# A change to a kernel

A Trainium2 kernel in Tile. Each change is traced through the code before it is run; then its result is given, and at the end why.

## The inputs

From the reference program:

~~~python
D_MODEL = 1024
BATCH = 1
SEQ = 512
DEPTH = 2
RWKV_WIDTH = D_MODEL // 2
RWKV_HEAD_DIM = 64
RWKV_HEADS = RWKV_WIDTH // RWKV_HEAD_DIM
W_LORA = 64
A_LORA = 64
G_LORA = 128
RWKV_PROJ = 3 * RWKV_WIDTH + W_LORA + A_LORA + G_LORA
RWKV_NORM_EPS = 64e-5
POOL_WINDOWS = (2, 4, 8, 16)
POOL_GROUPS = len(POOL_WINDOWS)
POOL_WIDTH = D_MODEL // 2
POOL_GROUP_DIM = POOL_WIDTH // POOL_GROUPS
EVEN_PROJ = RWKV_PROJ + POOL_WIDTH
CONV_CHANNELS = D_MODEL // 2
CONV_WIDTH = 31
RET_WIDTH = D_MODEL // 2
RET_HEAD_DIM = 64
RET_HEADS = RET_WIDTH // RET_HEAD_DIM
RET_CHUNK = 128
ROPE_BASE = 10000.0
ODD_PROJ = 2 * CONV_CHANNELS + 4 * RET_WIDTH
MIX_WIDTH = D_MODEL
MOE_GROUPS = 4
EXPERTS_PER_GROUP = 8
N_EXPERTS = MOE_GROUPS * EXPERTS_PER_GROUP
TOP_K_IN_GROUP = 2
D_EXPERT = 128
ALPHA = (2.0 * DEPTH) ** 0.25
BETA = (8.0 * DEPTH) ** -0.25
LN_EPS = 1e-5
kernel_name = "hybrid_rwkv7_pool_conformer_retention_hmoe"
_first_inputs = setup_inputs
~~~

## The kernel

This version passes the check below. Parts that the changes do not touch are left out, as marked.

~~~python
import math
from contextlib import ExitStack
import concourse.bass as bass
import concourse.tile as tile
from concourse import mybir
from concourse.masks import make_identity
from concourse._compat import with_exitstack
F32 = mybir.dt.float32
F32R = mybir.dt.float32r
BF16 = mybir.dt.bfloat16
I32 = mybir.dt.int32
AF = mybir.ActivationFunctionType
OP = mybir.AluOpType
AX = mybir.AxisListType
PSUM = bass.MemoryType.PSUM
DRAM = bass.MemoryType.DRAM
D = 1024
S = 512
NT = S // 128
KT = D // 128
ALPHA = 4.0 ** 0.25
LN_EPS = 1e-5
# ... lines 23 to 25 left out
class Flow:
# ... lines 27 to 29 left out
        self.free = {e: 0.0 for e in ("PE", "V", "A", "G", "D")}
# ... lines 31 to 33 left out
        self.columns, self.warm = {}, {0: False}
        self.pe, self.V, self.A, self.G, self.D = (
            Flow.Engine(self, n, e) for n, e in (("PE", nc.tensor), ("V", nc.vector), ("A", nc.scalar), ("G", nc.gpsimd),
                                                 ("D", nc.sync)))
# ... lines 38 to 69 left out
    def note(self, e, op, args, kw, r):
# ... lines 71 to 79 left out
        if k not in self.made:
            n, ring = self.enter(out.tensor)
            bufs = out.tensor.bufs or out.tensor.tag_meta.bufs
# ... lines 83 to 89 left out
        self.free[d] = t1
# ... lines 91 to 119 left out
        t, s = self.made.get(v.tensor.name, (0.0, "D"))
# ... lines 121 to 208 left out
class Kernel:
    def __init__(self, ctx, tc, a, out, dbg=None):
        self.ctx, self.tc, self.nc, self.a, self.out, self.dbg = ctx, tc, tc.nc, a, out, dbg or {}
    def mark(self, label):
        if "marks" in self.dbg:
            self.dbg["marks"].append((int(self.nc.get_next_instruction_name().split("-")[1]), label))
# ... lines 215 to 217 left out
    def setup(self):
        nc, a = self.nc, self.a
        cp = self.ctx.enter_context(self.tc.tile_pool(name="cp", bufs=1))
# ... lines 221 to 224 left out
        self.nhalf = cp.tile([128, 1], F32, name="nhalf")
# ... lines 226 to 230 left out
        self.xp = self.ctx.enter_context(self.tc.tile_pool(name="xp", bufs=1))
# ... lines 232 to 235 left out
    def split(self, hi, lo, src, eng=None):
        nc = self.nc
        nc.scalar.copy(hi, src)
        (eng or nc.vector).tensor_tensor(lo, src, hi.bitcast(F32), op=OP.subtract)
    def mixer0(self):
        nc, tc, a = self.nc, self.tc, self.a
        flow = self.flow = Flow(nc)
        V, G, A, PE = flow.V, flow.G, flow.A, flow.pe
        mm = PE.matmul
        H2 = (0, 64)
        ctx = ExitStack()
        with ctx:
            enter = ctx.enter_context
            sp = enter(tc.tile_pool(name="m0", bufs=1))
            wp = enter(tc.tile_pool(name="w0", bufs=2))
            rp = enter(tc.tile_pool(name="r0", bufs=1))
# ... lines 252 to 255 left out
            pi = enter(tc.tile_pool(name="pi", bufs=2, space=PSUM))
            py = enter(tc.tile_pool(name="py", bufs=1, space=PSUM))
# ... lines 258 to 274 left out
            def fetch(n):
                if n < len(items):
                    w, r0, nk, c0, m = items[n]
                    raws[n] = wp.tile([128, nk, m], F32, name="wr")
                    flow.D.dma_start(raws[n], w[128 * r0:128 * (r0 + nk), c0:c0 + m].rearrange("(k p) c -> p k c", p=128))
# ... lines 280 to 293 left out
            flow.made[self.x.tensor.name] = 2.5, "D"
# ... lines 295 to 298 left out
            w0, a0, kk, ka, rk, lb, psc = (vec[:, 14 + 4 * i:18 + 4 * i] for i in range(7))
# ... lines 300 to 386 left out
            def evacuate():
                n, begun = -1, set()
                for job in jobs:
                    if not isinstance(job, int):
                        for t, h in tokens(job[2]):
# ... lines 392 to 394 left out
                            xs = self.x[:, t, 512 * h:512 * h + 512]
# ... lines 396 to 437 left out
            def small(lhsT, rhs):
                return product((lhsT, rhs), [S], lambda ps: mm(ps, lhsT, rhs, start=True, stop=True), "A")
# ... lines 440 to 444 left out
            def prep():
                for i in range(4):
                    ci = slice(128 * i, 128 * i + 128)
# ... lines 448 to 532 left out
            def pair(shape):
# ... lines 534 to 544 left out
                    by = d["by"] = dp.tile([128, 2, 4, 2, 64], F32, name="by")
# ... lines 546 to 744 left out
            def heads():
                for i in range(4):
# ... lines 747 to 759 left out
                    rs = rp.tile([128, 2, 4], F32, name="rs")
# ... lines 761 to 827 left out
    def mixer1(self):
        nc, tc, a, x = self.nc, self.tc, self.a, self.x
        flow = self.flow = Flow(nc)
        V, G, A, PE = flow.V, flow.G, flow.A, flow.pe
        mm = PE.matmul
        ctx = ExitStack()
        with ctx:
            enter = ctx.enter_context
            wp = enter(tc.tile_pool(name="w1", bufs=2))
            bp = enter(tc.tile_pool(name="b1", bufs=2))
            sp = enter(tc.tile_pool(name="m1", bufs=1))
# ... lines 839 to 852 left out
            def fetch(n):
                if n < len(jobs):
                    w, r, nk, cols = shapes[jobs[n][0]](jobs[n][1])
                    raws[n] = wp.tile([128, nk, sum(m for _, m in cols)], F32, name="wr")
                    c0 = 0
                    for c, m in cols:
                        flow.D.dma_start(raws[n][:, :, c0:c0 + m],
                                         w[128 * r:128 * (r + nk), c:c + m].rearrange("(k p) c -> p k c", p=128))
                        c0 += m
            fetch(0)
# ... lines 863 to 868 left out
            fetch(1)
            rows = sp.tile([128, 2, D], F32, name="rows", tag="sgr")
            for i, n in enumerate(("ln_ffn_g", "ln_ffn_b")):
                nc.sync.dma_start(rows[:, i], a[n][0].unsqueeze(0).to_broadcast([128, D]))
# ... lines 873 to 886 left out
            bank = lambda pool, shape, name: flow.take(pool, [128] + shape, name, 2)
            def weights():
                for n in range(len(jobs)):
                    if n >= 2:
                        yield from wait(("wdone", n - 2))
                    raw = raws.pop(n)
                    hi = wp.tile(list(raw.shape), F32R, name="wh")
                    lo = wp.tile(list(raw.shape), F32R, name="wl")
                    cuts = [slice(0, raw.shape[1] // 2), slice(raw.shape[1] // 2, raw.shape[1])]
# ... lines 896 to 901 left out
                        (V if e == "V" else G).tensor_tensor(lo[:, k], raw[:, k], hi[:, k].bitcast(F32), op=OP.subtract)
                    halved[n] = hi, lo
                    done.add(("w", n))
                    fetch(n + 2)
            def join(t):
                xs = x[:, t, :]
                st = bp.tile([128, 2, 6], F32, name=f"jst{t}", bufs=1)
                for h in range(2):
                    yield "V", (xs,)
                    V.bn_stats(st[:, h, :], xs[:, 512 * h:512 * h + 512])
                mv = bp.tile([128, 2], F32, name=f"jmv{t}", bufs=1)
                V.bn_aggr(mv, st.rearrange("p a b -> p (a b)"))
                rs = bp.tile([128, 1], F32, name=f"jrs{t}", bufs=1)
                V.tensor_scalar(rs, mv[:, 1:2], LN_EPS, None, op0=OP.add)
                yield "G", (rs,)
                G.tensor_tensor(rs, rs, self.nhalf, op=OP.pow)
                yield "V", (rs,)
                nm = bp.tile([128, 1], F32, name=f"jnm{t}", bufs=1)
                V.scalar_tensor_tensor(nm, mv[:, 0:1], -1.0, rs, op0=OP.mult, op1=OP.mult)
                yield "A", (nm,)
                A.activation(xs, xs, AF.Identity, scale=rs, bias=nm)
                for g in range(2):
                    ps, room = yield from bank(pt, [4, 128], "pt")
                    yield "PE", (xs,)
# ... lines 926 to 928 left out
                    xf = bp.tile([128, 4, 128], F32, name="xf")
                    e = "V" if g else "A"
                    yield e, (ps,)
                    for k in range(4):
# ... lines 933 to 935 left out
                        else:
                            A.activation(xf[:, k], ps[:, k], AF.Identity, scale=lfg[:, c:c + 1], bias=lfb[:, c:c + 1])
                    flow.give(room)
                    ts = slice(128 * t, 128 * t + 128)
# ... lines 940 to 947 left out
            def affine():
                yield from wait("xT")
                for t in range(NT):
                    for i, op in enumerate((OP.mult, OP.add)):
                        yield "G", (x, rows)
                        G.tensor_tensor(x[:, t, :], x[:, t, :], rows[:, i], op=op)
# ... lines 954 to 974 left out
            def unit(parts, n=S):
# ... lines 976 to 979 left out
                for k, (lhs, rhs) in enumerate(parts):
# ... lines 981 to 984 left out
                    for p, q in ((0, 0), (0, 1), (1, 0)):
                        mm(ps, lhs[p], rhs[q], start=k == 0 and p + q == 0, stop=k == len(parts) - 1 and p == 1)
                done.add(("unit", k0))
            def dense():
                wts = {}
                for n, (what, i) in enumerate(jobs):
                    yield from wait(("w", n))
                    wt = halved.pop(n)
                    if what == "qkv":
                        for t in range(NT):
                            yield from wait(("xT", t))
                            ts = slice(128 * t, 128 * t + 128)
                            yield from unit([([q[k // 4][:, k % 4, ts] for q in xT], [w[:, k, :] for w in wt]) for k in range(KT)], 256)
                    elif what in ("conv", "gr"):
                        yield from wait("xT")
                        for j in range(2):
                            yield from unit([([w[:, k, 128 * j:128 * j + 128] for w in wt], [q[k // 4][:, k % 4, :] for q in xT])
                                             for k in range(KT)])
                        if (what, i) == ("gr", 1):
                            done.add("x^T")
                    elif what == "oc":
                        for t in range(NT):
                            yield from wait("mc")
                            ts = slice(128 * t, 128 * t + 128)
# ... lines 1009 to 1021 left out
            def rotate(ps, dst, t):
                src = ps.rearrange("p (h j e) -> p h j e", h=4, j=2)
                d4 = dst.rearrange("p (h j e) -> p h j e", h=4, j=2)
                cosb = cs[:, t, 0].unsqueeze(1).to_broadcast([128, 4, 32])
                sinb = cs[:, t, 1].unsqueeze(1).to_broadcast([128, 4, 32])
                tmp = bp.tile([128, 4, 2, 32], F32, name="rot")
                yield "V", (ps,)
                for j in range(2):
                    V.tensor_tensor(d4[:, :, j], src[:, :, j], cosb, op=OP.mult)
                    V.tensor_tensor(tmp[:, :, j], src[:, :, 1 - j], sinb, op=OP.mult)
                yield "G", (tmp,)
                G.tensor_tensor(d4[:, :, 0], d4[:, :, 0], tmp[:, :, 0], op=OP.subtract)
                G.tensor_tensor(d4[:, :, 1], d4[:, :, 1], tmp[:, :, 1], op=OP.add)
            def evacuate():
                n = 0
                for what, i in jobs:
                    if what == "or" and not i:
                        continue
                    for j in range({"qkv": 4, "conv": 2, "gr": 2, "oc": 4, "or": 8}[what]):
                        yield from wait(("unit", n))
                        ps = units[n]
                        if what == "qkv":
                            dst = qkv[j][:, i // 2, 256 * (i % 2):256 * (i % 2) + 256]
                            if i >= 4:
                                yield "A", (ps,)
                                A.copy(dst, ps)
                                if i == 5:
                                    done.add(("qkv", j))
                            else:
                                yield from rotate(ps, dst, j)
                        elif what == "conv":
                            if not j:
# ... lines 1054 to 1056 left out
                                u = us[i] = bp.tile([128, 30 + S], F32, name="u")
# ... lines 1058 to 1071 left out
                        else:
# ... lines 1073 to 1075 left out
                            xs = x[:, t, 512 * h:512 * h + 512]
                            V.scalar_tensor_tensor(xs, xs, ALPHA if what == "oc" else 1.0, ps, op0=OP.mult, op1=OP.add)
# ... lines 1078 to 1081 left out
            def conv_norm():
                yield from wait(*(("conv", i) for i in range(4)))
                for t in range(NT):
                    ts = slice(128 * t, 128 * t + 128)
# ... lines 1086 to 1090 left out
                    st = bp.tile([128, 6], F32, name="cst")
                    V.bn_stats(st, ps)
                    mv = bp.tile([128, 2], F32, name="cmv")
                    V.bn_aggr(mv, st)
                    rs = bp.tile([128, 1], F32, name="crs")
                    V.tensor_scalar(rs, mv[:, 1:2], LN_EPS, None, op0=OP.add)
                    yield "G", (rs,)
                    G.tensor_tensor(rs, rs, self.nhalf, op=OP.pow)
                    yield "V", (rs,)
                    cn = bp.tile([128, 4, 128], F32, name="cn")
                    V.tensor_scalar(cn.rearrange("p i c -> p (i c)"), ps, mv[:, 0:1], rs, op0=OP.subtract, op1=OP.mult)
                    flow.give(room)
                    ps, room = yield from bank(pt, [4, 128], "pt")
                    yield "PE", (cn,)
                    for i in range(4):
                        PE.transpose(ps[:, i], cn[:, i], self.ident)
                    yield "A", (ps,)
                    for i in range(4):
                        A.activation(acc[i][:, ts], ps[:, i], AF.Silu, scale=clg[:, i:i + 1], bias=clb[:, i:i + 1])
# ... lines 1110 to 1117 left out
                    (V if e == "V" else G).tensor_tensor(mc[1][:, i], acc[i], mc[0][:, i].bitcast(F32), op=OP.subtract)
                done.add("mc")
            def retention():
                R = None
                dmh = dm.rearrange("p (i g) t -> p g i t", g=2)
                for n in range(NT):
                    yield from wait(("qkv", n))
                    q, k, v = (qkv[n][:, j] for j in range(3))
                    qT = bp.tile([128, 4, 128], F32, name="qT")
                    kT = bp.tile([128, 4, 128], F32, name="kT")
# ... lines 1128 to 1133 left out
                    if n:
                        yield "V", (ps,)
                        qx = bp.tile([128, 4, 128], F32, name="qx")
# ... lines 1137 to 1145 left out
                    if n < NT - 1:
                        yield "G", (k,)
                        kz = bp.tile([128, 8, 64], F32, name="kz")
                        G.tensor_tensor(kz, k.rearrange("p (h d) -> p h d", h=8),
                                        ze[:, 0:8].unsqueeze(2).to_broadcast([128, 8, 64]), op=OP.mult)
# ... lines 1151 to 1154 left out
                    for i in range(4):
                        for g in range(2):
                            b = 64 * g
                            mm(pss[g][0][:, i], kT[b:b + 64, i], qT[b:b + 64, i], start=True, stop=True)
                    scs = []
                    for g in range(2):
                        yield "V", (pss[g][0],)
                        sc = bp.tile([128, 4, 128], F32, name="sc")
# ... lines 1163 to 1166 left out
                    for g in range(2):
# ... lines 1168 to 1171 left out
                        for i in range(4):
                            h = 2 * i + g
                            mm(pr[:, i], scs[g][:, i], v[:, 64 * h:64 * h + 64], start=True, stop=not n)
                            if n:
                                mm(pr[:, i], qx[b:b + 64, i], R[b:b + 64, i], start=False, stop=True)
                    if n < NT - 1:
                        pk, room = yield from bank(ps_, [4, 64], "ps")
                        yield "PE", (kz, v)
                        for h in range(8):
                            b = 64 * (h % 2)
                            mm(pk[b:b + 64, h // 2], kz[:, h], v[:, 64 * h:64 * h + 64], start=True, stop=True)
                        yield "V", (pk,)
                        Rn = bp.tile([128, 4, 64], F32, name="R")
# ... lines 1185 to 1193 left out
                    st = bp.tile([128, 8, 6], F32, name="rst")
                    mv = bp.tile([128, 8, 2], F32, name="rmv")
# ... lines 1196 to 1202 left out
                    rs = bp.tile([128, 8], F32, name="rrs")
                    V.tensor_scalar(rs, mv[:, :, 1], LN_EPS, None, op0=OP.add)
                    yield "G", (rs,)
                    G.tensor_tensor(rs, rs, self.nhalf.to_broadcast([128, 8]), op=OP.pow)
                    rn[n] = bp.tile([128, 4, 2, 64], F32, name="rn")
                    for g in range(2):
                        yield "V", (prs[g], mv)
                        V.tensor_tensor(rn[n][:, :, g], prs[g], mv[:, 4 * g:4 * g + 4, 0].unsqueeze(2).to_broadcast([128, 4, 64]),
                                        op=OP.subtract)
                    yield "V", (rn[n], rs)
                    V.tensor_tensor(rn[n], rn[n], rs.rearrange("p (g i) -> p i g", g=2).unsqueeze(3).to_broadcast([128, 4, 2, 64]),
                                    op=OP.mult)
                    done.add(("ret", n))
            def ret_norm():
                for n in range(NT):
# ... lines 1218 to 1220 left out
                    ts = slice(128 * n, 128 * n + 128)
# ... lines 1222 to 1227 left out
                    yr = bp.tile([128, 4, 128], F32, name="yr", bufs=1)
                    for i in range(4):
                        A.activation(yr[:, i], ps[:, i], AF.Identity, scale=gng[:, i:i + 1], bias=gnb[:, i:i + 1])
# ... lines 1231 to 1233 left out
                    mr[n] = [bp.tile([128, 4, 128], F32R, name=f"mr{j}") for j in range(2)]
# ... lines 1235 to 1239 left out
            def room(pool, name):
                def take(shape):
                    t, r = yield from bank(pool, shape, name)
                    return t, lambda: flow.give(r)
                return take
            begin = self.start(1, flow, bp, room(pt, "pt"), room(ps_, "ps"))
            flow.run([*(join(t) for t in range(NT)), *begin, ret_norm(), conv_norm(), retention(), evacuate(), kernels(), taps((0, 2)), taps((1, 3)), weights(),
                      affine(), dense()])
    def moments(self, pool, x):
# ... lines 1249 to 1254 left out
        rs = pool.tile([128, 1], F32, name="lrs")
        nc.vector.tensor_scalar(rs, mv[:, 1:2], LN_EPS, None, op0=OP.add)
        nc.gpsimd.tensor_tensor(rs, rs, self.nhalf, op=OP.pow)
        return mv[:, 0:1], rs
    def layer_norm(self, pool, x, g, b):
        mu, rs = self.moments(pool, x)
        self.nc.vector.scalar_tensor_tensor(x, x, mu, g, op0=OP.subtract, op1=OP.mult)
        self.nc.vector.scalar_tensor_tensor(x, x, rs, b, op0=OP.mult, op1=OP.add)
    def load_expert(self, L, e, tiles, dma):
        w13, w2 = tiles
        if isinstance(e, int):
            w1_, w3_, w2_ = (self.a[n][L, e] for n in ("e_w1", "e_w3", "e_w2"))
        else:
            w1_, w3_, w2_ = (self.a[n][L, bass.ds(e, 1)].rearrange("o p f -> (o p) f") for n in ("e_w1", "e_w3", "e_w2"))
        dma(w13[:, :, 0, :], w1_.rearrange("(k p) f -> p k f", p=128))
        dma(w13[:, :, 1, :], w3_.rearrange("(k p) f -> p k f", p=128))
        dma(w2, w2_)
        return tiles
    def start(self, L, flow, pool, turn, sums):
        a, x = self.a, self.x
        V, G, A, PE = flow.V, flow.G, flow.A, flow.pe
        mm = PE.matmul
        st = self.begun = {}
        done, wait = flow.done, flow.wait
        def ready():
            yield from wait("room")
            st["xt"] = self.xp.tile([128, 2, KT, 128], F32, name="x1")
            w13 = self.xp.tile([128, KT, 2, 128], F32, name="x2")
            rest = self.xp.tile([128, 2 * D], F32, name="x3")
            at = D
            def part(n):
                nonlocal at
                at += n
                return rest[:, at - n:at]
            rw = st["rw"] = part(KT * 36).rearrange("p (k e) -> p k e", e=36)
            rb = part(36)
            st["gc"], st["bc"] = gc, bc = part(KT), part(KT)
            st["ri"] = part(116)
            st["tri"] = part(256)
            st["dv"] = part(2 * NT).rearrange("p (t w) -> p t w", w=2)
            flow.D.dma_start(rest[:, D:at], a["c_moe"][L])
            st["lg"] = part(NT * 36).rearrange("p (t e) -> p t e", e=36)
            st["rc"] = rc = part(2 * 36).rearrange("p (j e) -> p j e", e=36)
            st["first"] = w13, rest[:, :D]
            ps, give = yield from sums([2, 36])
            yield "PE", (rw, bc)
            for k in range(KT):
                mm(ps[:, 0], bc[:, k:k + 1].to_broadcast([128, 128]), rw[:, k, :], start=k == 0, stop=k == KT - 1)
            yield "G", (rw,)
            G.tensor_tensor(rw, rw, gc.unsqueeze(2).to_broadcast([128, KT, 36]), op=OP.mult)
            yield "PE", (rw,)
            for k in range(KT):
                mm(ps[:, 1], self.ones.to_broadcast([128, 128]), rw[:, k, :], start=k == 0, stop=k == KT - 1)
# ... lines 1308 to 1312 left out
        def norms(t):
            yield from wait(("x", t))
            xs = x[:, t, :]
            ms = pool.tile([128, 2, 6], F32, name=f"lst{t}")
            for h in range(2):
                yield "V", (xs,)
                V.bn_stats(ms[:, h, :], xs[:, 512 * h:512 * h + 512])
            mv = pool.tile([128, 2], F32, name=f"lmv{t}")
            V.bn_aggr(mv, ms.rearrange("p a b -> p (a b)"))
            rs = pool.tile([128, 1], F32, name=f"lrs{t}")
            V.tensor_scalar(rs, mv[:, 1:2], LN_EPS, None, op0=OP.add)
            yield "G", (rs,)
            G.tensor_tensor(rs, rs, self.nhalf, op=OP.pow)
            st["mv", t], st["rs", t] = mv, rs
            done.add(("mv", t))
            yield "V", (rs,)
            nm = pool.tile([128, 1], F32, name=f"lnm{t}")
            V.scalar_tensor_tensor(nm, mv[:, 0:1], -1.0, rs, op0=OP.mult, op1=OP.mult)
            yield from wait(("turned", t))
            yield "A", (nm,)
            A.activation(xs, xs, AF.Identity, scale=rs, bias=nm)
            A.dma_start(self.xd[128 * t:128 * t + 128, :], xs)
        def logits(t):
# ... lines 1336 to 1338 left out
            xt, rw, rc, lg = (st[n] for n in ("xt", "rw", "rc", "lg"))
            for g in range(2):
# ... lines 1341 to 1346 left out
                A.copy(xt[:, t % 2, 4 * g:4 * g + 4], ps)
                give()
            done.add(("turned", t))
            ps, give = yield from sums([36])
            yield "PE", (xt,)
            for k in range(KT):
                mm(ps, xt[:, t % 2, k], rw[:, k, :], start=k == 0, stop=k == KT - 1)
# ... lines 1354 to 1357 left out
            yield "V", (lg, st["rs", t])
            V.scalar_tensor_tensor(lg[:, t], lg[:, t], st["rs", t], rc[:, 0], op0=OP.mult, op1=OP.add)
            done.add(("lg", t))
        self.xd = self.dp.tile([S, D], F32, name=f"xd{L}")
        return [ready()] + [f(t) for t in range(NT) for f in (logits, norms)]
    def moe(self, L, last):
        nc, tc, a, x = self.nc, self.tc, self.a, self.x
        V, G, A = nc.vector, nc.gpsimd, nc.scalar
        mm = nc.tensor.matmul
        ctx = ExitStack()
        with ctx:
            enter = ctx.enter_context
            sp = enter(tc.tile_pool(name="e", bufs=1))
            bp = enter(tc.tile_pool(name="eb", bufs=2))
            wp = enter(tc.tile_pool(name="ew", bufs=6))
            py = enter(tc.tile_pool(name="pyy", bufs=2, space=PSUM))
            pr = enter(tc.tile_pool(name="pr", bufs=2, space=PSUM))
            pt = enter(tc.tile_pool(name="pt", bufs=2, space=PSUM))
            ph = enter(tc.tile_pool(name="ph", bufs=2, space=PSUM))
            def load_expert(e, later=False):
                tiles = wp.tile([128, KT, 2, 128], F32, name="w13"), wp.tile([128, D], F32, name="w2")
                if later:
                    G.memset(tiles[0][0:1, 0, 0, 0:1], 0.0)
                return self.load_expert(L, e, tiles, nc.sync.dma_start)
# ... lines 1382 to 1388 stand in the diff
            it = sp.tile([128, S], F32, name="it")
            nc.sync.dma_start(it, a["c_tokens"])
            wq += [load_expert(e) for e in range(1, 3)]
            def load_rows(i):
                n = ("ln_mix_g", "ln_mix_b", "ln_ffn_g", "ln_ffn_b")[i]
                nc.sync.dma_start(rows[i], a[n][L].unsqueeze(0).to_broadcast([128, D]))
            load_rows(0)
            load_rows(1)
            manual = ExitStack()
            manual.enter_context(tc.manual_schedule())
            trb = sp.tile([128, 256], BF16, name="trb")
            G.tensor_copy(trb, tri)
            NG = 4
            xg = []
            for i in range(NG):
                t_ = sp.tile([128, D], F32, name=f"xg{i}")
                G.memset(t_, 0.0)
                xg.append(t_)
            def small(name, *shape, dt=F32):
                return sp.tile([128] + list(shape), dt, name=name)
            gl = lg[:, :, 0:4]
            el = lg[:, :, 4:36].rearrange("p t (g e) -> p t g e", g=4)
            def first_max(src, n, ir, tag):
                m = small("fm_m" + tag, NT)
                V.tensor_reduce(m, src, axis=AX.X, op=OP.max)
                v = small("fm_v" + tag, NT, n)
                V.tensor_tensor(v, src, m.unsqueeze(2).to_broadcast([128, NT, n]), op=OP.is_equal)
                V.tensor_tensor(v, v, ir.unsqueeze(1).to_broadcast([128, NT, n]), op=OP.mult)
                vm = small("fm_w" + tag, NT)
                V.tensor_reduce(vm, v, axis=AX.X, op=OP.max)
                oh = small("fm_o" + tag, NT, n)
                V.tensor_tensor(oh, v, vm.unsqueeze(2).to_broadcast([128, NT, n]), op=OP.is_equal)
                return m, oh
            gm, Go = first_max(gl, 4, ir4, "g")
            es = small("es", NT, 4, 8)
            V.tensor_tensor(es, el, Go.unsqueeze(3).to_broadcast([128, NT, 4, 8]), op=OP.mult)
            e8 = small("e8", NT, 8)
            V.tensor_reduce(e8, es.rearrange("p t g e -> p t e g"), axis=AX.X, op=OP.add)
            m1, o1 = first_max(e8, 8, ir8, "a")
            e8b = small("e8b", NT, 8)
            V.scalar_tensor_tensor(e8b, o1, -3e30, e8, op0=OP.mult, op1=OP.add)
            m2, o2 = first_max(e8b, 8, ir8, "b")
            oo = small("oo", NT, 8)
            V.tensor_tensor(oo, o1, o2, op=OP.add)
            def spread(dst, o):
                V.tensor_tensor(dst.rearrange("p t (g e) -> p t g e", g=4), o.unsqueeze(2).to_broadcast([128, NT, 4, 8]),
                                Go.unsqueeze(3).to_broadcast([128, NT, 4, 8]), op=OP.mult)
# ... lines 1436 to 1438 left out
            for t in range(NT):
                for u in range(t):
                    mm(pp[:, t], trb[:, 128:], M[:, u], start=u == 0, stop=False)
                mm(pp[:, t], trb[:, :128], M[:, t], start=t == 0, stop=True)
            for t in range(NT):
                mm(pp[:, 4], trb[:, 128:], M[:, t], start=t == 0, stop=t == NT - 1)
            E = small("E", 2, NT, 32)
            ev = small("ev", 2, NT, 5, 32, dt=BF16)
            for c, o in ((0, o1), (1, o2)):
                spread(E[:, c], o)
            dig = small("dig", 2, NT, 5)
            for c in range(2):
                V.tensor_copy(dig[:, c, :, 0:2], dv)
            def digits(c, w0, w1, oh, dst):
                n, m = w1 - w0, oh.shape[-1]
                V.tensor_tensor(dst[:, c, :, w0:w1], oh[:, c].unsqueeze(2).to_broadcast([128, NT, n, m]),
                                dig[:, c, :, w0:w1].unsqueeze(3).to_broadcast([128, NT, n, m]), op=OP.mult)
            for c in range(2):
                digits(c, 0, 2, E, ev)
            pos = small("pos", 2, NT)
            tmp = small("tmp", 2, NT, 32)
            V.tensor_tensor(tmp, E, pp[:, 0:4].unsqueeze(1).to_broadcast([128, 2, NT, 32]), op=OP.mult)
            V.tensor_reduce(pos, tmp, axis=AX.X, op=OP.add)
# ... lines 1462 to 1480 stand in the diff
                u = small(name + "u", n)
                V.tensor_scalar(u, f, 0.0, 1e6, op0=OP.is_equal, op1=OP.mult)
                xi = small(name + "x", n, dt=I32)
                V.scalar_tensor_tensor(xi, f, -1.0, u, op0=OP.add, op1=OP.add)
                V.tensor_scalar(f, f, -1.0, None, op0=OP.add)
                return xi, f
            xi, tk = tokens("ix", tb, 16)
            def fetch(p, idx):
                G.indirect_dma_start(
                    out=xg[p % NG], out_offset=None, in_=xd,
                    in_offset=bass.IndirectOffsetOnAxis(ap=idx, axis=0),
                    bounds_check=S - 1, oob_is_err=False)
            for p in range(NG):
                fetch(p, xi[:, p:p + 1])
            V.tensor_copy(cn, pp[:, 4])
            wq += [load_expert(e, e == 3) for e in range(3, 7)]
            if last:
# ... lines 1498 to 1500 left out
            V.tensor_tensor(ge, gl, gm.unsqueeze(2).to_broadcast([128, NT, 4]), op=OP.subtract)
            A.activation(ge, ge, AF.Exp)
            gw = small("gw", NT)
            V.tensor_reduce(gw, ge, axis=AX.X, op=OP.add)
            V.tensor_tensor(m2, m2, m1, op=OP.subtract)
            e21 = small("e21", NT)
            A.activation(e21, m2, AF.Exp)
            gates = small("gates", 2, NT)
            V.scalar_tensor_tensor(gates[:, 0], e21, 1.0, gw, op0=OP.add, op1=OP.mult)
            V.reciprocal(gates[:, 0], gates[:, 0])
            V.tensor_tensor(gates[:, 1], gates[:, 0], e21, op=OP.mult)
            gb = small("gb", 2, NT, dt=BF16)
            for w in range(2, 5):
                V.tensor_copy(gb, gates)
                V.tensor_copy(dig[:, :, :, w], gb)
                if w < 4:
                    V.tensor_tensor(gates, gates, gb, op=OP.subtract)
# ... lines 1518 to 1524 stand in the diff
                xt = xt or bp.tile([128, KT, 128], F32, name="xt")
                for g in groups:
                    ps = pt.tile([128, 4, 128], F32, name="pt")
                    for k in range(4):
                        kk = 4 * g + k
                        nc.tensor.transpose(ps[:, k], xrows[:, 128 * kk:128 * kk + 128], self.ident)
                    for k in range(4):
# ... lines 1532 to 1543 stand in the diff
                return hs
            def down(hs):
                ps = ph.tile([128, 128], F32, name="pth", tag="ph")
                nc.tensor.transpose(ps, hs, self.ident)
                hT = bp.tile([128, 128], F32, name="hT")
                A.copy(hT, ps)
                return hT
            def outputs(hT, ws):
                yh = bp.tile([128, D], F32R, name="yh", bufs=4)
                yl = bp.tile([128, D], F32R, name="yl", bufs=4)
# ... lines 1554 to 1582 stand in the diff
                V.memset(one32, 1.0)
                inc = small("inc", 32)
                V.tensor_tensor_scan(out=inc, data0=one32, data1=cnt, initial=0.0, op0=OP.mult, op1=OP.add)
# ... lines 1586 to 1594 stand in the diff
                ob = small("ob", 2, NT)
                pi = small("pi", 2, NT, dt=I32)
# ... lines 1597 to 1605 stand in the diff
                yield
                V.tensor_reduce(ob, tmp, axis=AX.X, op=OP.add)
                yield
                V.tensor_tensor(ob, ob, pf, op=OP.add)
                yield
                V.tensor_scalar(pf, pf, 0.0, None, op0=OP.is_gt)
# ... lines 1612 to 1644 stand in the diff
            def block_expert(n):
                return nc.values_load(ovf["bi"][0:1, n:n + 1], engines=[mybir.EngineType.SP], min_val=0, max_val=31)
            self.mark('exp')
            todo, parts, ovf = [], [], {}
            more = overflow()
            def some(n):
                for _ in range(n):
                    if todo:
                        combine(*todo.pop(0))
                    if p >= 4:
                        next(more, None)
            xt = columns(xg[0])
            for p in range(16):
                ws, wq = wq[:2], wq[2:]
                hs = hidden(xt, ws, gs[:, p:p + 1])
                if p + NG < 16:
                    fetch(p + NG, xi[:, p + NG:p + NG + 1])
                P = places(tk[:, p:p + 1])
                if p < 2:
                    for t in (2 * p, 2 * p + 1):
                        G.tensor_tensor(x[:, t, :], x[:, t, :], rows[0], op=OP.mult)
                        G.tensor_tensor(x[:, t, :], x[:, t, :], rows[1], op=OP.add)
                if p < 15:
                    xt = columns(xg[(p + 1) % NG], None, (0,))
                some(1)
                hT = down(hs)
                if p < 15:
                    columns(xg[(p + 1) % NG], xt, (1,))
                some(3)
                parts.append((P, outputs(hT, ws)))
# ... lines 1675 to 1722 stand in the diff
    s = np.arange(64)[:, None]
    t = np.arange(64)[None, :]
    m = np.zeros((8, 64, 64), np.float32)
    m[0] = (s // 2 == t // 2) & (s < t)
    for lev in range(1, 6):
        b = 1 << lev
        m[lev] = (s // (2 * b) == t // (2 * b)) & (s // b < t // b)
    m[6] = s < t
    m[7] = s <= t
    c["c_masks"] = np.concatenate([m, m], 1).transpose(1, 0, 2).copy()
    inv = np.zeros((4, 16), np.float32)
    for g in range(4):
        inv[g] = 1.0 / np.minimum(np.arange(16) + 1, 2 << g)
    c["c_invc"] = np.broadcast_to(inv, (128, 4, 16)).copy()
    c["c_id64"] = np.tile(np.eye(64, dtype=np.float32), (2, 1))
    p = np.arange(128)
    half = 32
    inv = 10000.0 ** (-np.arange(half, dtype=np.float32) / np.float32(half))
    ang = np.arange(S, dtype=np.float32)[:, None] * inv.astype(np.float32)[None, :]
    rot = np.stack([np.cos(ang), np.sin(ang)], 1).astype(np.float32)
    c["c_rot"] = rot.reshape(NT, 128, 2, half).transpose(1, 0, 2, 3).copy()
# ... lines 1744 to 1756 left out
def layouts(inputs):
    import numpy as np
    v = {k: np.asarray(a, np.float32) for k, a in inputs.items() if k[:2] in ("ev", "od", "ln", "rg", "re")}
# ... lines 1760 to 1774 left out
    for L in range(2):
        rw = np.concatenate([v["rg_w"][L], v["re_w"][L]], 1).reshape(KT, 128, 36).transpose(1, 0, 2).reshape(128, KT * 36)
        rb = np.broadcast_to(np.concatenate([v["rg_b"][L], v["re_b"][L]]), (128, 36))
        moe.append(np.concatenate([rw, rb, col(v["ln_mix_g"][L]), col(v["ln_mix_b"][L]), io, tri, dv], 1))
# ... lines 1779 to 1781 left out
def trunk_kernel(ctx: ExitStack, tc: tile.TileContext, a, out, dbg=None):
    k = Kernel(ctx, tc, a, out, dbg)
    k.setup()
    k.mark("mix0")
    k.mixer0()
    k.mark("moe0")
    k.moe(0, False)
    k.mark("mix1")
    k.mixer1()
    k.mark("moe1")
    k.moe(1, True)
def kernel(**inputs):
# ... lines 1794 to 1800 left out
    for name, v in {**inputs, **constants(), **layouts(inputs)}.items():
        v = _np.ascontiguousarray(v)
        arrays[f"in_{name}_dram"] = v
        aps[name] = nc.dram_tensor(f"in_{name}_dram", v.shape, _mybir.dt.from_np(v.dtype), kind="ExternalInput").ap()
    out = nc.dram_tensor("out_0_dram", (1, S, D), _mybir.dt.float32, kind="ExternalOutput").ap()
# ... lines 1806 to 1809 left out
~~~

## The check

Each version is built for the chip and then run in the instruction-level simulator with its race detector on. The run must end, and the outputs must be finite and agree with the reference within bounds. A version can fail by a data race, a semaphore race, a deadlock, NaN or inf, wrong values, a read of memory that it has not written, or a refusal by the build. The simulator fills memory that was never written with NaN and refuses most reads of bytes that still belong to an earlier tile. Tile gives a tile its slot at its first write; tiles of one tag take their slots in the order in which the code first writes them, while other ready work may be reordered; a deadlock over slots is found when the kernel is built.

## Change 1, to the kernel above

~~~diff
--- before.py
+++ after.py
@@ -1382,7 +1382,7 @@
             xd = self.xd
             st = self.begun
             gc, bc, lg, dv, ri, tri = (st[n] for n in ("gc", "bc", "lg", "dv", "ri", "tri"))
-            ir4, ir8, i64, i16 = ri[:, 0:4], ri[:, 28:36], ri[:, 36:100], ri[:, 100:116]
+            ir4, ir8, i64 = ri[:, 0:4], ri[:, 28:36], ri[:, 36:100]
             wq = [self.load_expert(L, 0, st["first"], nc.sync.dma_start)]
             room = [self.xp.tile([128, 2 * D], F32, name=f"x{n}") for n in ((1, 0) if last else (1,))]
             rows = [r[:, D * i:D * i + D] for r in room for i in range(2)]
@@ -1462,19 +1462,24 @@
             cn = small("cn", 32)
             poh = small("poh", 2, NT, 64, dt=BF16)
             def slots(dst, p):
-                V.tensor_tensor(dst.rearrange("p c t s -> p (c t) s"), i64.unsqueeze(1).to_broadcast([128, 2 * NT, 64]),
-                                p.rearrange("p c t -> p (c t)").unsqueeze(2).to_broadcast([128, 2 * NT, 64]), op=OP.is_equal)
+                n = dst.shape[-1]
+                for c in range(2):
+                    V.tensor_tensor(dst[:, c], i64[:, :n].unsqueeze(1).to_broadcast([128, NT, n]),
+                                    p[:, c].unsqueeze(2).to_broadcast([128, NT, n]), op=OP.is_equal)
             slots(poh, pos)
             tb = pr.tile([128, 2, 16], F32, name="prt", tag="pr")
-            def table(dst, oh, src, w0, w1):
-                for j in range(2):
+            def table(dst, oh, src, w0, w1, parts=2):
+                m = oh.shape[-1]
+                for j in range(parts):
                     n = 0
                     for c in range(2):
                         for t in range(NT):
-                            mm(dst[64 * j:64 * j + 64], oh[:, c, t],
-                               src[:, c, t, w0:w1].rearrange("p w (e j) -> p j w e", j=2)[:, j], start=n == 0, stop=n == 7)
+                            mm(dst[m * j:m * j + m], oh[:, c, t],
+                               src[:, c, t, w0:w1].rearrange("p w (e j) -> p j w e", j=parts)[:, j], start=n == 0, stop=n == 7)
                             n += 1
-            table(tb, poh, ev, 0, 2)
+                    yield
+            for _ in table(tb, poh, ev, 0, 2):
+                pass
             def tokens(name, tab, n):
                 f = small(name + "f", n)
                 V.tensor_reduce(f, tab[:, 0:2].rearrange("p w e -> p e w"), axis=AX.X, op=OP.add)
@@ -1518,7 +1523,8 @@
             for c in range(2):
                 digits(c, 2, 5, E, ev)
             tg = py.tile([128, 3, 16], F32, name="ptg", tag="py")
-            table(tg, poh, ev, 2, 5)
+            for _ in table(tg, poh, ev, 2, 5):
+                pass
             gs = small("gs", 16)
             V.tensor_reduce(gs, tg.rearrange("p w e -> p e w"), axis=AX.X, op=OP.add)
             def columns(xrows, xt=None, groups=(0, 1)):
@@ -1532,12 +1538,14 @@
                         kk = 4 * g + k
                         A.activation(xt[:, kk], ps[:, k], AF.Identity, scale=gc[:, kk:kk + 1], bias=bc[:, kk:kk + 1])
                 return xt
+            def shares(ws):
+                n = 128 // len(ws)
+                return [slice(n * j, n * j + n) for j in range(len(ws))]
             def hidden(xt, ws, gate):
                 hp = ph.tile([128, 2, 128], F32, name="ph")
                 for k in range(KT):
-                    for j in range(2):
-                        mm(hp[64 * j:64 * j + 64], xt[:, k, 64 * j:64 * j + 64], ws[j][0][:, k],
-                           start=k == 0, stop=k == KT - 1)
+                    for w, r in zip(ws, shares(ws)):
+                        mm(hp[r], xt[:, k, r], w[0][:, k], start=k == 0, stop=k == KT - 1)
                 hs = bp.tile([128, 128], F32, name="hs")
                 A.activation(hs, hp[:, 0], AF.Silu)
                 V.scalar_tensor_tensor(hs, hs, gate, hp[:, 1], op0=OP.mult, op1=OP.mult)
@@ -1554,29 +1562,29 @@
                 for half in range(2):
                     ps = py.tile([128, 512], F32, name="py")
                     h = slice(512 * half, 512 * half + 512)
-                    for j in range(2):
-                        mm(ps[64 * j:64 * j + 64], hT[:, 64 * j:64 * j + 64], ws[j][1][:, h], start=True, stop=True)
+                    for w, r in zip(ws, shares(ws)):
+                        mm(ps[r], hT[:, r], w[1][:, h], start=True, stop=True)
                     self.split(yh[:, h], yl[:, h], ps)
                 return yh, yl
             def places(tok):
                 P = bp.tile([128, S], F32R, name="P", bufs=4)
                 V.tensor_scalar(P, it, tok, None, op0=OP.is_equal)
                 return P
-            def combine(parts, t, half, scale):
+            def combine(parts, t, half, scale, total=None):
                 ps = pr.tile([128, 512], F32, name="pcm", tag="pr")
                 ops = [(P, y) for P, ys in parts for y in ys]
                 for n, (P, y) in enumerate(ops):
                     mm(ps, P[:, 128 * t:128 * t + 128], y[:, 512 * half:512 * half + 512],
                        start=n == 0, stop=n == len(ops) - 1)
                 xs = x[:, t, 512 * half:512 * half + 512]
-                V.scalar_tensor_tensor(xs, xs, scale, ps, op0=OP.mult, op1=OP.add)
+                V.scalar_tensor_tensor(xs, xs, scale, ps, op0=OP.mult, op1=OP.add, accum_out=total)
             def overflow():
                 cnt = small("cnt", 32)
-                V.tensor_scalar(cnt, cn, -1.0, 0.0, op0=OP.add, op1=OP.max)
+                V.tensor_scalar(cnt, cn, -33.0, 0.0, op0=OP.add, op1=OP.max)
                 ci = small("ci", 32, dt=I32)
                 V.tensor_copy(ci, cnt)
                 yield
-                V.tensor_scalar(ci, ci, 6, None, op0=OP.arith_shift_right)
+                V.tensor_scalar(ci, ci, 5, None, op0=OP.arith_shift_right)
                 V.tensor_copy(cnt, ci)
                 yield
                 one32 = small("one32", 32)
@@ -1586,9 +1594,9 @@
                 yield
                 tot = small("tot", 2, dt=I32)
                 V.tensor_copy(tot[:, 0:1], inc[:, 31:32])
-                V.tensor_scalar(tot[:, 1:2], inc[:, 31:32], 1.0, None, op0=OP.add)
+                V.tensor_scalar(tot[:, 1:2], inc[:, 31:32], 3.0, None, op0=OP.add)
                 yield
-                V.tensor_scalar(tot[:, 1:2], tot[:, 1:2], 1, None, op0=OP.arith_shift_right)
+                V.tensor_scalar(tot[:, 1:2], tot[:, 1:2], 2, None, op0=OP.arith_shift_right)
                 exc = small("exc", 32)
                 V.tensor_tensor(exc, inc, cnt, op=OP.subtract)
                 yield
@@ -1597,9 +1605,10 @@
                 pq = small("pq", 2, NT, dt=I32)
                 pf = small("pf", 2, NT)
                 V.tensor_copy(pi, pos)
-                V.tensor_scalar(pq, pi, 6, None, op0=OP.arith_shift_right)
+                V.tensor_scalar(pq, pi, 5, None, op0=OP.arith_shift_right)
                 yield
                 V.tensor_copy(pf, pq)
+                V.tensor_scalar(pf, pf, -1.0, 0.0, op0=OP.add, op1=OP.max)
                 t8 = tmp.rearrange("p c t e -> p (c t) e")
                 V.tensor_tensor(t8, E.rearrange("p c t e -> p (c t) e"), exc.unsqueeze(1).to_broadcast([128, 2 * NT, 32]),
                                 op=OP.mult)
@@ -1612,33 +1621,31 @@
                 V.tensor_tensor(ob, ob, pf, op=OP.mult)
                 yield
                 V.tensor_scalar(ob, ob, -1.0, None, op0=OP.add)
-                V.tensor_scalar(pq, pi, 63, None, op0=OP.bitwise_and)
+                V.tensor_scalar(pq, pi, 31, None, op0=OP.bitwise_and)
                 yield
                 V.tensor_copy(pf, pq)
-                slots(poh, pf)
+                slots(poh[..., :32], pf)
                 yield
-                oe = small("oe", 2, NT, 16)
-                V.tensor_tensor(oe.rearrange("p c t b -> p (c t) b"), i16.unsqueeze(1).to_broadcast([128, 2 * NT, 16]),
-                                ob.rearrange("p c t -> p (c t)").unsqueeze(2).to_broadcast([128, 2 * NT, 16]), op=OP.is_equal)
-                eo = small("eo", 2, NT, 5, 16, dt=BF16)
+                i32 = i64[:, :32]
+                slots(tmp, ob)
+                eo = ev
                 for c in range(2):
-                    digits(c, 0, 5, oe, eo)
+                    digits(c, 0, 5, tmp, eo)
                     yield
                 to = pr.tile([128, 5, 8], F32, name="pro", tag="pr")
-                table(to, poh, eo, 0, 5)
-                yield
+                yield from table(to, poh[..., :32], eo, 0, 5, 4)
                 xo, ko = tokens("io", to, 8)
                 go = small("go", 8)
                 V.tensor_reduce(go, to[:, 2:5].rearrange("p w e -> p e w"), axis=AX.X, op=OP.add)
                 yield
-                be = small("be", 16, 32)
-                V.tensor_tensor(be, inc.unsqueeze(1).to_broadcast([128, 16, 32]),
-                                i16.unsqueeze(2).to_broadcast([128, 16, 32]), op=OP.is_le)
-                bf = small("bf", 16)
+                be = small("be", 32, 32)
+                V.tensor_tensor(be, inc.unsqueeze(1).to_broadcast([128, 32, 32]),
+                                i32.unsqueeze(2).to_broadcast([128, 32, 32]), op=OP.is_le)
+                bf = small("bf", 32)
                 V.tensor_reduce(bf, be, axis=AX.X, op=OP.add)
                 yield
                 V.tensor_scalar(bf, bf, 31.0, None, op0=OP.min)
-                bi = small("bi", 16, dt=I32)
+                bi = small("bi", 32, dt=I32)
                 V.tensor_copy(bi, bf)
                 yield
                 ovf.update(xo=xo, ko=ko, go=go, bi=bi, tot=tot)
@@ -1675,48 +1682,64 @@
                 wq += [load_expert(e) for e in (2 * p + 7, 2 * p + 8) if e < 32]
                 if len(parts) == 2:
                     todo += [(parts, t, h, 1.0 if p > 1 else ALPHA) for t in range(NT) for h in range(2)]
-                    parts = []
+                    parts0, parts = parts, []
             xo, ko, go, bi, tot = (ovf[n] for n in ("xo", "ko", "go", "bi", "tot"))
-            wq = [load_expert(block_expert(n)) for n in range(2)]
-            for q in range(2):
-                fetch(q, xo[:, q:q + 1])
-            while todo:
-                combine(*todo.pop(0))
+            wq = [load_expert(block_expert(n)) for n in range(4)]
+            fetch(0, xo[:, 0:1])
             manual.close()
+            def finish(t, sums):
+                xs = x[:, t]
+                nm, ss, rs = (bp.tile([128, 1], F32, name=n) for n in ("fnm", "fss", "frs"))
+                V.scalar_tensor_tensor(nm, sums[:, 0:1], sums[:, 1:2], mean, op0=OP.add, op1=OP.mult)
+                A.activation(bp.tile([128, D], F32, name="fsq", bufs=1), xs, AF.Square, bias=nm, accum_out=ss)
+                V.tensor_scalar(rs, ss, 1.0 / D, LN_EPS, op0=OP.mult, op1=OP.add)
+                G.tensor_tensor(rs, rs, self.nhalf, op=OP.pow)
+                V.scalar_tensor_tensor(xs, xs, nm, rows[2], op0=OP.add, op1=OP.mult)
+                V.scalar_tensor_tensor(xs, xs, rs, rows[3], op0=OP.mult, op1=OP.add)
+                nc.sync.dma_start(self.out[0, 128 * t:128 * t + 128, :], xs)
+            def rest(parts):
+                for t in range(NT):
+                    sums = bp.tile([128, 2], F32, name="fsum")
+                    for half in range(2):
+                        combine(parts, t, half, 1.0, sums[:, half:half + 1] if last else None)
+                    if last:
+                        finish(t, sums)
+            if last:
+                mean = small("mean", 1)
+                V.memset(mean, -1.0 / D)
             self.mark('ovf')
-            nov = nc.values_load(tot[0:1, 0:1], min_val=0, max_val=15)
-            with tc.If(nov > 0):
-                ws = [wq, [load_expert(block_expert(n)) for n in (2, 3)]]
-                xts = [columns(xg[q]) for q in range(2)]
-                Ps = [places(ko[:, q:q + 1]) for q in range(2)]
-                hs = [hidden(xts[q], ws[q], go[:, q:q + 1]) for q in range(2)]
-                parts = [(Ps[q], outputs(down(hs[q]), ws[q])) for q in range(2)]
-                for t in range(NT):
-                    for half in range(2):
-                        combine(parts, t, half, 1.0)
-                npairs = nc.values_load(tot[0:1, 1:2], min_val=0, max_val=8)
-                with tc.If(npairs > 2):
+            nov = nc.values_load(tot[0:1, 0:1], min_val=0, max_val=28)
+            with tc.If(nov > 0) as some_more:
+                xt = columns(xg[0])
+                P = places(ko[:, 0:1])
+                hs = hidden(xt, wq, go[:, 0:1])
+                while len(todo) > 6:
+                    combine(*todo.pop(0))
+                hT = down(hs)
+                while todo:
+                    combine(*todo.pop(0))
+                more = [(P, outputs(hT, wq))]
+                quads = nc.values_load(tot[0:1, 1:2], min_val=0, max_val=7)
+                with tc.If(quads > 1):
                     xc = small("xc", 1, dt=I32)
                     kc = small("kc", 1)
                     gt = small("gt", 1)
-                    ec = small("ec", 2, dt=I32)
-                    with tc.For_i(2, npairs, 1) as i:
+                    ec = small("ec", 4, dt=I32)
+                    with tc.For_i(1, quads, 1) as i:
                         V.tensor_copy(xc, xo[:, bass.ds(i, 1)])
                         V.tensor_copy(kc, ko[:, bass.ds(i, 1)])
                         V.tensor_copy(gt, go[:, bass.ds(i, 1)])
-                        V.tensor_copy(ec, bi.rearrange("p (q j) -> p q j", j=2)[:, bass.ds(i, 1)].rearrange("p o j -> p (o j)"))
+                        V.tensor_copy(ec, bi.rearrange("p (q j) -> p q j", j=4)[:, bass.ds(i, 1)].rearrange("p o j -> p (o j)"))
                         fetch(0, xc)
                         ws = [load_expert(nc.values_load(ec[0:1, j:j + 1], engines=[mybir.EngineType.SP], min_val=0,
-                                                         max_val=31)) for j in range(2)]
-                        pair = [(places(kc), outputs(down(hidden(columns(xg[0]), ws, gt)), ws))]
+                                                         max_val=31)) for j in range(4)]
+                        quad = [(places(kc), outputs(down(hidden(columns(xg[0]), ws, gt)), ws))]
                         for t in range(NT):
                             for half in range(2):
-                                combine(pair, t, half, 1.0)
-            self.mark('comb')
-            if last:
-                for t in range(NT):
-                    self.layer_norm(bp, x[:, t, :], rows[2], rows[3])
-                    nc.sync.dma_start(self.out[0, 128 * t:128 * t + 128, :], x[:, t, :])
+                                combine(quad, t, half, 1.0)
+                rest(more)
+            with some_more.Else():
+                rest(parts0)
 def constants():
     import numpy as np
     c = {}
~~~

### Trace

1. The diff, in its order.
 - `i16` goes; `i64[:, :32]` replaces it later.
 - `slots` becomes a loop over c whose width comes from `dst`.
 - `table` becomes a generator with `m` and `parts`, yielding after each j. Two callers drain it; the overflow call uses four parts into `to` (tag "pr").
 - `shares` is new; `hidden` and `outputs` take two or four weight pairs, writing 64 or 32 PSUM partitions each.
 - `combine` gains `accum_out=total`.
 - `overflow` uses blocks of 32 rather than 64; `oe`/`eo` become `tmp`/`ev`; `be`, `bf`, `bi` grow to 32.
 - The tail preloads four experts into tag "w13"/"w2" (6 slots), fetches one gather, and has an If/Else with `rest` and `finish`.

2. Slot arithmetic. `cn` is an expert's count n and `pos` a zero-based place, as the old `>> 6` and `& 63` require. Blocks are now max(n-33,0)>>5: n=64 gives 31>>5=0, n=65 gives 1, n=96 gives 1, n=97 gives 2. For `pos`: 63 gives 63>>5=1, minus 1 is 0, so not overflow; 64 gives 1; 96 gives 2. The place in a block is `pos & 31`. `ob` is exc+pf-1, masked; entries not in overflow become -1, which matches no entry of `i32`. Consistent.

3. Do 28 and 7 bound the counts? Tokens × 2 give 1024 entries, and one expert has at most 512. A block count b ≥ 1 needs at least 33+32b entries, and 512 entries give b=14. Two experts give at most 28; three give 99+32B ≤ 1024, so 28. Then (28+3)>>2 = 7 quads, within 8 columns of `xo`, and `bi` of 32 splits into 8 by 4.

4. Table with four parts. `poh[..., :32]` gives m=32; `src` is [128,5,32], split "(e j)" with j=4 into [128,5,8]; the output is `to[32j:32j+32]`, shape [32,5,8]. Block b lands in column b//4, partitions 32(b%4), which is how `ec` and `shares` pick experts. Does `start` in one j clear another's sum? The Trainium skill's PSUM page says the cleared zone is a bank by the 32-partition quadrants written; each j owns one quadrant. The same holds in `hidden`, where four groups are open at once in one bank: ranges 0, 32, 64 and 96 are separate quadrants, and all four are column tiles of one row span, so no row-tile collision arises.

5. Reuse of `ev` and `tmp`. `ev` has readers in `table(tb...)` and `table(tg...)`, both issued in the text before `overflow` starts. `tmp` is last read by `V.tensor_reduce(ob, tmp...)`, and `slots(tmp, ob)` follows on V. `digits` then reads all of `tmp` [2,4,32] and writes all of `ev` [2,4,5,32]. Tile tracks the write after read across engines.

6. Does the generator finish? `some` advances it four times per p from p=4, 48 in all; the visible yields number 21 with the added four. `ovf` is filled before it is read.

7. `to` now lives across more yields. After j=0, `combine` allocates `pcm` in the same tag "pr" with two slots; until `tokens("io", to, 8)` four combines pass, since `todo` holds items at every p from 4. Is there a cycle? `to` takes A and the first `pcm` takes B. The second needs a slot: a strict rotation would want A, held until V reads `to`, after PE instructions queued behind it. The allocator instead takes slots from a free pool, and B is released after V's `scalar_tensor_tensor` of the first `pcm`, which waits for no later PE work. Each later `pcm` reuses B. On that account no cycle forms, though this is a risk that the old single yield did not have.

8. `todo` at the end. Eight items are appended at odd p; the next two trips pop 4+4. At p=15 the queue is empty before the append, so it holds exactly `parts0` for 4×2 tiles, scale 1.0. The If pops 2, then 6; the Else runs `rest(parts0)` over the same eight. Each branch adds them once. `rest(more)` and `finish` also stand in both, so neither branch leaves an output row unwritten.

9. Expert slots. Experts 1 to 31 are loads 0 to 30 of the tag, and the four overflow loads are 31 to 34. Load 34 needs load 28 (expert 29, used at p=14) free. Loop loads 35 to 38 need 29 to 32: experts 30 and 31, then the first two overflow experts, last read by `hidden` and `outputs` inside the If before the loop. Those tiles begin outside the If and must be released inside it. The readers precede the loop in the same branch, so the dependency points backwards; how the build places that release is not printed. A doubt remains there.

10. Other tiles across the branch. `P`, `yh` and `yl` have four slots: p=14 and 15 hold two, the If adds one, the loop one. `xt`, `hs` and `hT` need only predecessors already read. `xg[0]` was last read for p=12, and out-of-range rows keep finite old data.

11. `finish`. `sums` gets each half's total of the updated `xs`; (s0+s1)·(-1/1024) is the negated mean. Square with bias `nm` and `accum_out=ss` gives the sum of squared deviations; rs = (ss/D+eps)^-0.5; then (x+nm)·g·rs+b. `rows[2]`, `rows[3]` exist when `last`, as the removed `layer_norm` call used them. `fsq` is written before any reader, and nothing reads it. `mean` is memset before the If. GpSimd touches only SBUF here.

12. Space. `fsq` adds 4096 bytes and `be` 2048; `oe` and `eo` give back 512+1280, and small tiles change by a few hundred. A sum of the visible tiles is: ew 73728, eb 51200 plus 4352, it and xg 18432, x 16384, four xp tiles 32768, small ones about 14336, near 211200 of about 212,800. The constants in `cp` and the size of `x0` are left out, so the total cannot be closed; the identity (512) and the scalars fit in the remaining bytes, about 1,600.

13. Forecast. Arithmetic, indices, PSUM quadrants and branch contents all close. The riskiest new access is the second `pcm` written while `to` holds a slot, closed by free-pool allocation and V's earlier read of the first `pcm`. Residual doubts are the release of expert tiles inside the If and the tight SBUF total. No certain fault follows, so a pass is expected.

Verdict before the run: it passes the check (chance of passing: 68 in 100).

### Result

The version deadlocked.

~~~text
DeadlockException: Deadlock detected!
Tile w13_5795 (needed by I-5761, BassTileConditionalBlock from kernel.py::1723) is waiting for a slot of tag 'w13' (without tag= or offset=, a tile's tag is its name) of pool 'ew' (bufs=6); only 4 of that tag's slots are held (by w13_5553, w13_5568, w13_5583, w13_5598), but this control-flow block can't start until as many are free as its body uses.
If the tiles on a line above must be live at the same time, raise bufs= for their tag or give some of them another tag.
  line 1829, in kernel: with _tile.TileContext(nc) as tc:
~~~

## Trying a fix

Line 1723 is `with tc.If(quads > 1)`, counted from the last hunk's header. The message says its block needs tag 'w13' for w13_5795, while 4 of the 6 slots are held. The holders are likely the four loads of `wq = [load_expert(block_expert(n)) for n in range(4)]`, made outside `tc.If(nov > 0)` and read inside it. The loop body's four `load_expert` calls want 4 more: 4 + 4 = 8, against 6. The readers' earlier place in the branch evidently freed nothing in time, as step 9 had hoped. Widening `range(2)` to `range(4)` at both places set it off. One repair is quads without new expert slots. Two more buffers cost 24576 bytes per partition, which step 12's total lacks, so the loop should refill `wq`'s tiles.

~~~diff
--- before.py
+++ after.py
@@ -1732,6 +1732,7 @@
                         V.tensor_copy(ec, bi.rearrange("p (q j) -> p q j", j=4)[:, bass.ds(i, 1)].rearrange("p o j -> p (o j)"))
                         fetch(0, xc)
-                        ws = [load_expert(nc.values_load(ec[0:1, j:j + 1], engines=[mybir.EngineType.SP], min_val=0,
-                                                         max_val=31)) for j in range(4)]
+                        ws = [self.load_expert(L, nc.values_load(ec[0:1, j:j + 1], engines=[mybir.EngineType.SP], min_val=0,
+                                                                 max_val=31), w, nc.sync.dma_start)
+                              for j, w in enumerate(wq)]
                         quad = [(places(kc), outputs(down(hidden(columns(xg[0]), ws, gt)), ws))]
                         for t in range(NT):
~~~

The inner block now takes no 'w13' or 'w2' slot, so the four held ones suffice and SBUF does not grow. Tile must order each refill after the matmuls that read the old weights, as it does for `xg[0]`, refilled in the same loop. Tags P, yh and yl come to exactly four: two from `parts0`, one in `more`, one in the loop. That tight count, and a fault hidden behind the deadlock, are the remaining risks. Chance of passing: 77 in 100.

The patched version passed the check.

The pass confirms that refilling the held tiles of `wq` closes the slot deadlock, and that nothing it hid fails the check; the patched version was not run on a chip. The patch cures the fault for the check and keeps quads of 32-entry blocks. It gives up separate weight tiles for the loop: the first refill waits for the reads of the first quad. Where Tile releases the held tiles stays inferred. The printed code shows no other place to mend.

## Why change 1 failed

As the message puts it, this conditional block can't start until as many slots of tag 'w13' are free as its body uses: here the four that its loop newly loads. Tiles first written before the outer `tc.If(nov > 0)` likely stay held until that block ends. The older code was safe by count alone: two experts loaded before the block, two in it and two in the loop filled the six slots exactly.

On a chip. The build stops while the instructions are being ordered, so no program exists and nothing reaches a chip.

The trace in hindsight. Step 9 reached the place and left it. It counted rightly that the loop's loads need the slots of the first two overflow experts, then leaned, with a doubt noted, on their coming free because "The readers precede the loop in the same branch, so the dependency points backwards". Reads issued earlier do not show that a slot is given back inside the block.

The sum could have been made from printed lines: `bufs=6`, four preloads plus four loop loads, and the passing kernel's smaller groups, which fit without any release. Tile also schedules a conditional block as a discrete unit, so the slots its body needs belong to one sum with those still held.

Step 7 closes on a free-pool allocator. The patched version keeps the same "pr" lines and passed, which bears out that no cycle forms there. Step 8 says that `rest(more)` stands in both branches, which is false: the Else calls `rest(parts0)`. Its conclusion holds, since each of the two calls runs `finish` for every t when `last` is set. Step 13 calls step 9 a residual doubt, though the sum exceeded the buffers unless a release came inside the enclosing block. It also ranks the second `pcm` as the riskiest access, which is the wrong place.

To carry over. When a change moves tile allocations across a `tc.If` or `tc.For_i`, add the slots of each tag held from before the block to the slots its body uses, without counting on a release inside the enclosing block of tiles held from before it, and compare the sum with `bufs`. Tiles of the body may take turns in a tag's slots where none of these is held from before the block: the many `pcm` tiles of the patched If pass with two slots.
